# A change to a kernel

A Trainium2 kernel in Tile for eight cores. Each change is traced through the code before it is run; then its result is given, and at the end why.

## The inputs

From the reference program:

~~~python
D_MODEL = 1024
BATCH = 1
SEQ = 2048
DEPTH = 1
HEAD_DIM = 64
N_ATTN_HEADS = 8
N_KV_HEADS = 2
N_GMLP_GROUPS = 8
GMLP_GROUP_DIM = 64
ATTN_WIDTH = N_ATTN_HEADS * HEAD_DIM
KV_WIDTH = N_KV_HEADS * HEAD_DIM
GMLP_WIDTH = N_GMLP_GROUPS * GMLP_GROUP_DIM
MIX_WIDTH = ATTN_WIDTH + GMLP_WIDTH
IN_WIDTH = ATTN_WIDTH + 2 * KV_WIDTH + 2 * GMLP_WIDTH
WINDOW = 128
BLOCK = 128
CHUNK = 128
N_BUCKETS = 32
MAX_DISTANCE = 128
D_FF = -(-8 * D_MODEL // (3 * 256)) * 256
ALPHA = (2 * DEPTH) ** 0.25
BETA = (8 * DEPTH) ** -0.25
LN_EPS = 1e-5
NEG_INF = -1e30
kernel_name = "hymba_gmlp_swa_sink_deepnorm_adaln"
_first_inputs = setup_float32
_narrow_inputs = setup_float32
~~~

The reference program's inputs, by name, type and shape, before any split over the cores:

~~~text
x: bfloat16 [1, 2048, 1024]
c: bfloat16 [1, 1024]
rel_bias: bfloat16 [32, 8]
w_ada: bfloat16 [1, 1024, 6144]
b_ada: bfloat16 [1, 6144]
w_in: bfloat16 [1, 1024, 1792]
b_in: bfloat16 [1, 1792]
attn_sinks: bfloat16 [1, 8]
gmlp_ln_g: bfloat16 [1, 512]
gmlp_ln_b: bfloat16 [1, 512]
gmlp_w_s: bfloat16 [1, 8, 128, 128]
gmlp_b_s: bfloat16 [1, 8, 128]
attn_out_g: bfloat16 [1, 512]
gmlp_out_g: bfloat16 [1, 512]
w_out: bfloat16 [1, 1024, 1024]
ln1_g: bfloat16 [1, 1024]
ln1_b: bfloat16 [1, 1024]
w_gate_up: bfloat16 [1, 1024, 5632]
w_down: bfloat16 [1, 2816, 1024]
ln2_g: bfloat16 [1, 1024]
ln2_b: bfloat16 [1, 1024]
~~~

## The kernel

This version passes the check below.

~~~python
import math
import numpy as np
import ml_dtypes
import concourse.bass as bass
import concourse.tile as tile
from concourse import mybir
from concourse.libnrt import ArmIdentity
from concourse.replica_groups import get_dma_mask_from_physical
BF = mybir.dt.bfloat16
F32 = mybir.dt.float32
ALU = mybir.AluOpType
ACT = mybir.ActivationFunctionType
AX = mybir.AxisListType
D = 1024
KC = 8
FF = 2816
NF = 22
ALPHA = 2.0 ** 0.25
EPS = 1e-5
NEG = -1e30
GROUPS = [list(range(8))]
LOGICAL = {a.logical: a for a in (ArmIdentity(k, n=128) for k in range(128))}
CORES = ("core_a", "core_b", "hbm")
def input_shard_spec():
    return {"c": (None, CORES), "w_ada": (None, CORES, None)}
def _bucket(n):
    n = np.maximum(np.asarray(n), 0)
    nf = np.maximum(n, 16).astype(np.float32)
    large = 16 + (np.log(nf / np.float32(16)) / math.log(8.0) * 16).astype(np.int32)
    large = np.minimum(large, 31)
    return np.where(n < 16, n, large)
def _consts():
    bf = ml_dtypes.bfloat16
    sq = np.zeros((128, 256), np.float32)
    sq[:, 0:128] = np.eye(128)
    sq[:, 128:256] = np.triu(np.ones((128, 128)))
    small = np.zeros((40, 384 + 512 + 4 + 512), np.float32)
    for k in range(384):
        d = k - 127
        small[_bucket(d) if 0 <= d < 128 else 32, k] = 1.0
    for g in range(8):
        small[g, 384 + g * 64 : 384 + (g + 1) * 64] = 1.0
        small[32 + g, 384 + g * 64 : 384 + (g + 1) * 64] = 1.0
    for r in range(36):
        small[r, 896 + r % 4] = 1.0
        small[r, 900 + (r % 4) * 128 : 900 + (r % 4 + 1) * 128] = 1.0
    small[36, 898:900] = 1.0
    halo = np.zeros((8, 1), np.float32)
    halo[0, 0] = NEG
    return sq.astype(bf), small.astype(bf), halo
def kernel(tc, ins, outs):
    nc = tc.nc
    out = outs[0]
    sq_np, small_np, halo_np = _consts()
    sq_d = nc.inline_tensor(sq_np, name="csq")
    small_d = nc.inline_tensor(small_np, name="csmall")
    halo_d = nc.inline_tensor(halo_np, name="chalo")
    def row(name, lo=0, n=None):
        a = ins[name][0:1, :]
        return a if n is None else a[:, lo : lo + n]
    def dap(name, off, ap):
        return bass.AP(ins[name], off, ap)
    SYNC = mybir.DependencyInfo(mybir.DependencyClass.Sync, mybir.DependencyReason.DATA)
    def after(inst, gate):
        tc.add_manual_dep(inst.ins, gate.ins.name, SYNC, reason="load order")
        return inst
    bulk = []
    def load(dst, src, gate=None, depth=3):
        d = nc.sync.dma_start(out=dst, in_=src)
        if gate is not None:
            after(d, gate)
        elif len(bulk) >= depth:
            after(d, bulk[-depth])
        bulk.append(d)
        return d
    with (
        tc.tile_pool(name="pers", bufs=1) as pp,
        tc.tile_pool(name="wg", bufs=8) as pwg,
        tc.tile_pool(name="wo", bufs=1) as pwo,
        tc.tile_pool(name="zz", bufs=2) as pz,
        tc.tile_pool(name="sm", bufs=2) as psm,
        tc.tile_pool(name="ps", bufs=8, space=bass.MemoryType.PSUM) as pps,
        tc.tile_pool(name="dr", bufs=1, space=bass.MemoryType.DRAM) as pdr,
        tc.manual_schedule(),
    ):
        def bank(dt=F32, n=None, name="bank"):
            return pps.tile([128, n or (512 if dt == F32 else 1024)], dt, name=name, tag="bank")
        early = tc.tile_pool(name="early", bufs=1)
        pe_ = early.__enter__()
        cT = pp.tile([128, 1], BF, name="cT")
        nc.sync.dma_start(out=cT[:], in_=dap("c", 0, [[1, 128], [1, 1]]))
        wadaA = pwg.tile([128, 2048], BF, name="wadaA", tag="wgu")
        nc.scalar.dma_start(out=wadaA[:], in_=ins["w_ada"][0, :, 0:2048])
        brow = pp.tile([33, 1024], BF, name="brow")
        nc.scalar.dma_start(out=brow[0:33:32, :], in_=dap("b_in", 768, [[0, 2], [1, 1024]]))
        sq = pp.tile([128, 256], BF, name="sq")
        nc.scalar.dma_start(out=sq[:], in_=sq_d[:, :])
        ident = sq[:, 0:128]
        triu = sq[:, 128:256]
        small = pp.tile([40, 1412], BF, name="small")
        sc = pp.tile([128, 1], BF, name="sc")
        nc.scalar.activation(sc[:], cT[:], ACT.Silu)
        pid = nc.sync.partition_id()
        own = pid * 256
        x = pp.tile([128, 2, 1024], BF, name="x")
        nc.sync.dma_start(out=x[:], in_=ins["x"][0, bass.ds(own, 256), :].rearrange("(b p) d -> p b d", p=128))
        nc.sync.dma_start(out=small[:], in_=small_d[:, :])
        recvA = pp.tile([37, 512], BF, name="recvA")
        nc.vector.memset(recvA[32:37, :], 1.0)
        recvB = [pp.tile([36, 512], BF, name=f"recvB{i}") for i in range(2)]
        nc.sync.dma_start(out=recvA[32:36, :], in_=dap("b_ada", 0, [[512, 4], [1, 512]]))
        ws = pwg.tile([128, 8, 128], BF, name="ws", tag="wgu")
        rel = pp.tile([33, 8], BF, name="rel")
        ones = pp.tile([33, 128], BF, name="ones")
        scr = pp.tile([128, 32], BF, name="scr")
        mhalf = pp.tile([128, 8], F32, name="mhalf")
        nc.vector.memset(mhalf[:], -0.5)
        warm_act = pp.tile([128, 8], BF, name="warm_act")
        nc.vector.memset(rel[32:33, :], NEG)
        nc.vector.memset(ones[:], 1.0)
        nc.sync.dma_start(out=rel[0:32, :], in_=ins["rel_bias"][:, :])
        bq = pp.tile([128, 6], BF, name="bq")
        nc.vector.tensor_copy(scr[:], sc[:].to_broadcast([128, 32]))
        def ada_mm(src):
            p = bank(name="ada")
            for j in range(4):
                nc.tensor.matmul(p[32 * j : 32 * j + 32, :], scr[:], src[:, 512 * j : 512 * j + 512],
                                 start=True, stop=True, tile_position=(0, 32 * j))
            return p
        modA = pe_.tile([128, 512], BF, name="modA")
        pA = [bank(name="ada") for _ in range(2)]
        for h in range(2):
            for j in range(4):
                nc.tensor.matmul(pA[h][32 * j : 32 * j + 32, 0:256], scr[:], wadaA[:, 512 * j + 256 * h : 512 * j + 256 * h + 256],
                                 start=True, stop=True, tile_position=(0, 32 * j))
        nc.vector.tensor_copy(modA[:, 0:256], pA[0][:, 0:256])
        gateA = nc.scalar.activation(modA[:, 256:512], pA[1][:, 0:256], ACT.Copy)
        with tc.collective(replica_groups=GROUPS, shared_outs=[recvA[0:32, :]], sems=1) as cc:
            (s0,) = cc.sems
            inc = cc.remote_dma_broadcast_einops(recvA[0:32, :], modA[0:128:32, :], remote_sem=s0,
                                                 repeat="R j f -> S (R j) f")
            cc.wait_inc(s0, inc, acquire=[recvA[0:32, :]])
        kvT = pe_.tile([128, 3, 256], BF, name="kvT")
        collB = tc.collective(replica_groups=GROUPS, shared_outs=[recvB[0][0:32], recvB[1][0:32], kvT[:, 0]], sems=3)
        ccB = collB.__enter__()
        winv = ins["w_in"][0].rearrange("(k p) n -> p k n", p=128)
        win = pe_.tile([128, KC, 1792], BF, name="win")
        wadaB = pwg.tile([128, 2, 2048], BF, name="wadaB", tag="wgu")
        wadaBv = ins["w_ada"][0, :, 2048:6144].rearrange("p (s n) -> p s n", s=2)
        wo = pwo.tile([128, KC, 1024], BF, name="wo", tag="wo")
        H0, H1 = slice(0, 4), slice(4, 8)
        load(win[:, :, 512:768], winv[:, :, 512:768], gate=gateA)
        nc.sync.dma_start(out=bq[:, 4:6], in_=dap("b_in", 512, [[1, 128], [128, 2]]))
        load(win[:, H0, 1280:1792], winv[:, H0, 1280:1792])
        load(win[:, H1, 1280:1792], winv[:, H1, 1280:1792])
        nc.sync.dma_start(out=bq[0:64, 0:4], in_=dap("b_in", 0, [[1, 64], [64, 4]]))
        nc.sync.dma_start(out=bq[64:128, 0:4], in_=dap("b_in", 256, [[1, 64], [64, 4]]))
        hT = pe_.tile([128, KC, 256], BF, name="hT")
        def x_transpose(b):
            p = bank(BF, name="xTp")
            src = x[:, b, :]
            for k in range(KC):
                nc.tensor.transpose(p[:, k * 128 : (k + 1) * 128], src[:, k * 128 : (k + 1) * 128], ident)
            return p
        def modulate(eng, dst, src, k):
            if eng is nc.scalar:
                nc.scalar.activation(dst, src, ACT.Identity, scale=mA[:, 8 + k : 9 + k], bias=mA[:, k : k + 1])
            else:
                nc.vector.tensor_scalar(dst, src, mA[:, 8 + k : 9 + k], mA[:, k : k + 1], ALU.mult, ALU.add)
        def warm(n):
            p = bank(name="warm")
            for _ in range(n):
                nc.tensor.matmul(p[:, 0:256], ident, sq[:], start=True, stop=True)
        def bias_pair(what):
            ps = [bank(name="pg") for _ in range(2)]
            for b in range(2):
                nc.tensor.matmul(ps[b][:], ones[32 * b : 32 * b + 1, :], brow[32 * b : 32 * b + 1, what * 512 : what * 512 + 512],
                                 start=True, stop=False, tile_position=(32 * b, 0))
            return ps
        pgv = bias_pair(1)
        warm(4)
        pxt = [x_transpose(b) for b in range(2)]
        pm = bank(name="pmA")
        pmv = pm[:, 0:16].rearrange("p (i j) -> p i j", i=4)
        for i in range(4):
            nc.tensor.matmul(pmv[:, i, :], recvA[:, i * 128 : (i + 1) * 128], small[0:37, 896:900], start=True, stop=True)
        mA = pp.tile([128, 16], F32, name="mA")
        pmr = pm[:, 0:16].rearrange("p (i j) -> p j i", i=4)
        mAv = mA[:].rearrange("p (j i) -> p j i", j=4)
        nc.vector.tensor_copy(mAv[:], pmr[:])
        for k in range(KC):
            ks = slice(k * 128, (k + 1) * 128)
            modulate(nc.vector, hT[:, k, 0:128], pxt[0][:, ks], k)
            if k < 6:
                modulate(nc.scalar, hT[:, k, 128:256], pxt[1][:, ks], k)
        for k in (6, 7):
            modulate(nc.vector, hT[:, k, 128:256], pxt[1][:, k * 128 : k * 128 + 128], k)
        pb = bank(name="pbias")
        nc.tensor.matmul(pb[0:8, 0:384], rel[:], small[0:33, 0:384], start=True, stop=True)
        eb = pp.tile([8, 384], BF, name="eb")
        nc.vector.tensor_copy(eb[:], pb[0:8, 0:384])
        warm(1)
        edr = pdr.tile([8, 384], BF, name="edr")
        bkf = pp.tile([128, 2], F32, name="bkf")
        load(win[:, H0, 0:512], winv[:, H0, 0:512])
        nc.sync.dma_start(out=edr[:], in_=eb[:])
        hmask = pp.tile([128, 1], F32, name="hmask")
        nc.sync.dma_start(out=hmask[:], in_=halo_d[bass.ds(pid, 1), :].to_broadcast([128, 1]))
        sink = pp.tile([128, 8], BF, name="sink")
        nc.sync.dma_start(out=sink[:], in_=dap("attn_sinks", 0, [[0, 128], [1, 8]]))
        load(win[:, H1, 0:512], winv[:, H1, 0:512])
        bias = pe_.tile([128, 8, 3, 128], BF, name="bias")
        edr_ap = edr[:]
        nc.sync.dma_start(out=bias[:, :, 0:2, :], in_=bass.AP(edr_ap.tensor, edr_ap.offset, [[1, 128], [384, 8], [1, 256]]))
        load(wadaB[:, 0, :], wadaBv[:, 0, :])
        load(win[:, H0, 768:1280], winv[:, H0, 768:1280])
        bs = pp.tile([40, 128], BF, name="bs")
        lng = pp.tile([128, 2, 512], BF, name="lng")
        og = pp.tile([128, 8], BF, name="og")
        nc.sync.dma_start(out=recvB[0][32:36, :], in_=dap("b_ada", 2048, [[512, 4], [1, 512]]))
        def late_loads(gB):
            load(win[:, H1, 768:1280], winv[:, H1, 768:1280], gate=gB)
            nc.sync.dma_start(out=lng[:, 0, :], in_=dap("gmlp_ln_g", 0, [[0, 128], [1, 512]]))
            nc.sync.dma_start(out=lng[:, 1, :], in_=dap("gmlp_ln_b", 0, [[0, 128], [1, 512]]))
            nc.sync.dma_start(out=ws[:], in_=ins["gmlp_w_s"][0].rearrange("g t s -> t g s"))
            load(wo[:, 0:2, :], wov[:, 0:2, :])
            nc.sync.dma_start(out=og[:, 0:4], in_=dap("attn_out_g", 0, [[1, 128], [128, 4]]))
            nc.sync.dma_start(out=og[:, 4:8], in_=dap("gmlp_out_g", 0, [[1, 128], [128, 4]]))
            for o in (0, 32):
                nc.sync.dma_start(out=bs[o : o + 8, :], in_=ins["gmlp_b_s"][0])
            load(wo[:, 2:4, :], wov[:, 2:4, :])
            load(wadaB[:, 1, :], wadaBv[:, 1, :])
            nc.sync.dma_start(out=recvB[1][32:36, :], in_=dap("b_ada", 4096, [[512, 4], [1, 512]]))
            load(wo[:, 4:6, :], wov[:, 4:6, :])
        def late_loads2(gB):
            load(wo[:, 6:8, :], wov[:, 6:8, :], gate=gB)
            nc.sync.dma_start(out=l1c[:, 0, :], in_=dap("ln1_g", 0, [[1, 128], [128, 8]]))
            nc.sync.dma_start(out=l1c[:, 1, :], in_=dap("ln1_b", 0, [[1, 128], [128, 8]]))
            for g in range(8):
                load_wgu(pwg, g, tag="wgu")
                if g == 3:
                    load_rows("ln1_g", "ln1_b")
        wov = ins["w_out"][0].rearrange("(k p) n -> p k n", p=128)
        l1c = pp.tile([128, 2, 8], BF, name="l1c")
        wguv = ins["w_gate_up"][0].rearrange("(k p) n -> p k n", p=128)
        wgu = []
        def load_wgu(pool, g, **kw):
            t = pool.tile([128, KC, 512], BF, name=f"wgu{g}", **kw)
            load(t[:, :, 0:256], wguv[:, :, g * 256 : (g + 1) * 256])
            load(t[:, :, 256:512], wguv[:, :, FF + g * 256 : FF + (g + 1) * 256])
            wgu.append(t)
        lnb = {}
        def load_rows(*names):
            for nm in names:
                lnb[nm] = pp.tile([128, 1024], BF, name="bc_" + nm)
                nc.sync.dma_start(out=lnb[nm][:], in_=dap(nm, 0, [[0, 128], [1, 1024]]))
        def rsqrt(dst, src, eps, scale=None):
            n = src.shape[-1]
            t = psm.tile([128, 8], F32, name="rs", tag="rs")
            if scale is None:
                nc.vector.tensor_scalar(t[:, 0:n], src, eps, None, ALU.add)
            else:
                nc.vector.tensor_scalar(t[:, 0:n], src, scale, eps, ALU.mult, ALU.add)
            nc.gpsimd.tensor_tensor(dst, t[:, 0:n], mhalf[:, 0:n], ALU.pow)
        def proj_g(b, what, p, ks=range(KC)):
            lo = 768 + what * 512
            for k in ks:
                nc.tensor.matmul(p[:], hT[:, k, b * 128 : (b + 1) * 128], win[:, k, lo : lo + 512],
                                 start=False, stop=(k == KC - 1))
            return p
        def gelu(b, what, p):
            t = pe_.tile([128, 512], BF, name=f"gel{b}{what}")
            nc.scalar.activation(t[:], p[:], ACT.Gelu_apprx_tanh)
            return t
        def g3(t):
            return t[:].rearrange("p (g c) -> p g c", g=8)
        def bc64(t):
            return t[:].unsqueeze(2).to_broadcast([128, 8, 64])
        def gmlp_center(b, gv):
            gsum = psm.tile([128, 8], F32, name="gsum", tag="gsum")
            nc.vector.tensor_reduce(gsum[:], g3(gv), AX.X, ALU.add)
            mean = psm.tile([128, 8], F32, name="mean", tag="mean")
            nc.vector.tensor_scalar(mean[:], gsum[:], 1.0 / 64, None, ALU.mult)
            vn = pe_.tile([128, 512], BF, name=f"vn{b}")
            nc.gpsimd.tensor_tensor(g3(vn), g3(gv), bc64(mean), ALU.subtract)
            sqv = pe_.tile([128, 512], BF, name=f"sqv{b}")
            nc.gpsimd.tensor_tensor(sqv[:], vn[:], vn[:], ALU.mult)
            return vn, sqv
        def gmlp_rstd(vn, sqv):
            gvar = psm.tile([128, 8], F32, name="gvar", tag="gvar")
            nc.vector.tensor_reduce(gvar[:], g3(sqv), AX.X, ALU.add)
            grs = psm.tile([128, 8], F32, name="grs", tag="grs")
            rsqrt(grs[:], gvar[:], EPS, 1.0 / 64)
            return vn, grs
        def gmlp_affine(vn, grs):
            nc.gpsimd.tensor_tensor(g3(vn), g3(vn), bc64(grs), ALU.mult)
            nc.gpsimd.tensor_tensor(vn[:], vn[:], lng[:, 0, :], ALU.mult)
            nc.gpsimd.tensor_tensor(vn[:], vn[:], lng[:, 1, :], ALU.add)
        nc.vector.tensor_copy(bkf[:], bq[:, 4:6])
        pkv = [bank(name="pkv") for _ in range(2)]
        for k in range(KC):
            for w in range(2):
                nc.tensor.matmul(pkv[w][:, 0:256], win[:, k, 512 + w * 128 : 640 + w * 128], hT[:, k, :],
                                 start=(k == 0), stop=(k == KC - 1))
        nc.vector.tensor_scalar(kvT[:, 1:3, 0:128], pkv[0][:, 0:256].rearrange("p (b t) -> p b t", b=2), bkf[:, 0:1], None, ALU.add)
        nc.scalar.activation(kvT[:, 1:3, 128:256], pkv[1][:, 0:256].rearrange("p (b t) -> p b t", b=2),
                             ACT.Identity, bias=bkf[:, 1:2])
        nc.scalar.activation(warm_act[:], mhalf[:], ACT.Gelu_apprx_tanh)
        v = pe_.tile([128, 3, 2, 65], BF, name="v")
        nc.gpsimd.memset(v[:, :, :, 64:65], 1.0)
        for arm in tc.SwitchCoreId([mybir.EngineType.Pool], n=128):
            rank = arm.logical % 8
            nxt, prv = (LOGICAL[arm.logical - rank + (rank + d) % 8] for d in (1, 7))
            ccB.remote_dma(kvT[:, 0], kvT[:, 2], remote_sem=ccB.sems[2], pid=nxt.pa.pnc, routing_id=nxt.pa.rid,
                           dma_engine_mask=get_dma_mask_from_physical(arm.pa.phys, nxt.pa.phys))
            ccB.wait_inc(ccB.sems[2], get_dma_mask_from_physical(prv.pa.phys, arm.pa.phys).bit_count(), acquire=[kvT[:, 0]])
        for b in range(2):
            proj_g(b, 1, pgv[b])
        vb = [gelu(b, 1, pgv[b]) for b in range(2)]
        nc.scalar.activation(warm_act[:], mhalf[:], ACT.Exp)
        def v_transpose():
            p = bank(BF, name="vtp")
            for b in range(3):
                nc.tensor.transpose(p[:, b * 128 : (b + 1) * 128], kvT[:, b, 128:256], ident)
            return p
        def v_evac(p):
            nc.scalar.activation(v[:, :, :, 0:64], p[:, 0:384].rearrange("p (b g c) -> p b g c", b=3, g=2), ACT.Copy)
        nsink = pp.tile([128, 8], F32, name="nsink")
        bqf = pp.tile([128, 4], F32, name="bqf")
        nc.vector.tensor_scalar(bqf[:], bq[:, 0:4], 0.125, None, ALU.mult)
        vc = [gmlp_center(b, vb[b]) for b in range(2)]
        nc.vector.tensor_scalar(nsink[:].rearrange("p (i g u) -> p g i u", g=2, i=2),
                                sink[:].rearrange("p (g i u) -> p g i u", g=2, i=2), -1.0, None, ALU.mult)
        ogf = pp.tile([128, 8], F32, name="ogf")
        qT = pe_.tile([128, 4, 256], BF, name="qT")
        def proj_q(i):
            p = bank(name="pq")
            for k in range(KC):
                for g in range(2):
                    c = (i + 4 * g) * 64
                    nc.tensor.matmul(p[64 * g : 64 * g + 64, 0:256], win[:, k, c : c + 64], hT[:, k, :],
                                     start=(k == 0), stop=(k == KC - 1), tile_position=(0, 64 * g))
            nc.scalar.activation(qT[:, i, :], p[:, 0:256], ACT.Identity, bias=bqf[:, i : i + 1], scale=0.125)
        gbc = pp.tile([128, 2, 1024], BF, name="gbc")
        modB = pe_.tile([128, 2, 512], BF, name="modB")
        def ada_b(s):
            p = ada_mm(wadaB[:, s, :])
            gB = nc.scalar.activation(modB[:, s, :], p[:], ACT.Copy)
            inc = ccB.remote_dma_broadcast_einops(recvB[s][0:32], modB[0:128:32, s, :], remote_sem=ccB.sems[s],
                                                  repeat="R j f -> S (R j) f")
            ccB.wait_inc(ccB.sems[s], inc, acquire=[recvB[s][0:32]])
            if s == 1:
                collB.__exit__(None, None, None)
            return gB
        def gate_rows(w, s, j0, eng):
            for h in range(2):
                p = bank(name="pgb")
                nc.tensor.matmul(p[:], small[0:36, 900 + (j0 + h) * 128 : 1028 + (j0 + h) * 128], recvB[s][:, :],
                                 start=True, stop=True)
                dst = gbc[:, w, h * 512 : (h + 1) * 512]
                if eng is nc.vector:
                    nc.vector.tensor_scalar(dst, p[:], 1.0 / ALPHA, None, ALU.mult)
                else:
                    nc.scalar.activation(dst, p[:], ACT.Copy, scale=1.0 / ALPHA)
        def fold(eng, k):
            eng.tensor_tensor(wo[:, k, :], wo[:, k, :], gbc[:, 0, :], ALU.mult)
        def columns2():
            pm = bank(name="pmB")
            pmv = pm[:, 0:32].rearrange("p (s i j) -> p s i j", s=2, i=4)
            for s in range(2):
                for i in range(4):
                    nc.tensor.matmul(pmv[:, s, i, :], recvB[s][:, i * 128 : (i + 1) * 128], small[0:36, 896:900], start=True, stop=True)
            return pm
        def columns2_out(pm):
            mB = pp.tile([128, 16], F32, name="mB")
            pmr = pm[:, 0:32].rearrange("p (s i j) -> p s j i", s=2, i=4)
            nc.vector.tensor_copy(mB[:, 0:8].rearrange("p (j i) -> p j i", j=2), pmr[:, 0, 2:4, :])
            nc.vector.tensor_scalar(mB[:, 8:16].rearrange("p (j i) -> p j i", j=2), pmr[:, 1, 0:2, :], 1.0, None, ALU.add)
            ab = pp.tile([128, 2, 8], F32, name="ab")
            nc.vector.tensor_tensor(ab[:, 0, :], l1c[:, 0, :], mB[:, 8:16], ALU.mult)
            nc.vector.tensor_tensor(ab[:, 1, :], l1c[:, 1, :], mB[:, 8:16], ALU.mult)
            nc.vector.tensor_tensor(ab[:, 1, :], ab[:, 1, :], mB[:, 0:8], ALU.add)
            return ab
        att = [dict(), dict()]
        def qk(b, i2):
            a = att[b]
            pts = a[i2] = [bank(name="lgA"), bank(name="lgB")]
            for u in range(2):
                i = i2 * 2 + u
                for half in range(2):
                    lo = 64 * half
                    nc.tensor.matmul(pts[half][:, u * 256 : (u + 1) * 256], qT[lo : lo + 64, i, b * 128 : (b + 1) * 128],
                                     kvT[lo : lo + 64, b : b + 2, 0:128], start=True, stop=True,
                                     tile_position=(lo, 0))
        def row_max(b, i2):
            a = att[b]
            pts = a[i2]
            if i2 == 0:
                for nm in ("rmax", "negm"):
                    a[nm] = psm.tile([128, 8], F32, name=nm, tag=nm)
                a["P"] = pe_.tile([128, 8, 256], BF, name=f"P{b}")
            rmax, negm = a["rmax"], a["negm"]
            bt = bias[:, :, 2::-2, ::-1] if b == 0 else bias[:, :, 1::-1, ::-1]
            for u in range(2):
                for half in range(2):
                    h, n = i2 * 2 + u + 4 * half, i2 * 4 + half * 2 + u
                    sl = pts[half][:, u * 256 : (u + 1) * 256].rearrange("p (s j) -> p s j", s=2)
                    nc.vector.tensor_tensor_reduce(sl, sl, bt[:, h], 1.0, NEG, ALU.add, ALU.max, rmax[:, n : n + 1])
            ns = slice(i2 * 4, i2 * 4 + 4)
            nc.vector.scalar_tensor_tensor(negm[:, ns], rmax[:, ns], -1.0, nsink[:, ns], ALU.mult, ALU.min)
        def exps(b, i2, halves=(0, 1)):
            a = att[b]
            pts = a[i2]
            for half in halves:
                for u in range(2):
                    h, n = i2 * 2 + u + 4 * half, i2 * 4 + half * 2 + u
                    nc.scalar.activation(a["P"][:, h, :], pts[half][:, u * 256 : (u + 1) * 256], ACT.Exp,
                                         bias=a["negm"][:, n : n + 1])
        def sink_exp(b):
            a = att[b]
            a["es"] = psm.tile([128, 8], F32, name="es", tag="es")
            def nat(t):
                return t[:].rearrange("p (i g u) -> p g i u", g=2, i=2)
            nc.vector.tensor_tensor(a["es"][:].rearrange("p (g i u) -> p g i u", g=2, i=2), nat(a["negm"]), nat(nsink), ALU.subtract)
            nc.scalar.activation(a["es"][:], a["es"][:], ACT.Exp)
        ORDER = [0, 1, 4, 5, 2, 3, 6, 7]
        def p_transpose(b, q4, eng):
            a = att[b]
            if q4 == 0:
                a["PT"] = pe_.tile([128, 8, 2, 128], BF, name=f"PT{b}")
            p = bank(BF, name="ptp")
            for n, h in enumerate(ORDER[q4 * 4 : q4 * 4 + 4]):
                for half in range(2):
                    o = (n * 2 + half) * 128
                    nc.tensor.transpose(p[:, o : o + 128], a["P"][:, h, half * 128 : (half + 1) * 128], ident)
            dst = a["PT"][:, q4 * 4 : q4 * 4 + 4].rearrange("p a b c -> p (a b c)")
            if eng is nc.vector:
                nc.vector.tensor_copy(dst, p[:])
            else:
                nc.scalar.activation(dst, p[:], ACT.Copy)
        def pv(b):
            pv_mm(b)
            return pv_out(b)
        def pv_mm(b):
            a = att[b]
            po = a["po"] = [bank(name="po") for _ in range(2)]
            for n, h in enumerate(ORDER):
                for half in range(2):
                    nc.tensor.matmul(po[h // 4][:, (h % 4) * 65 : (h % 4) * 65 + 65], a["PT"][:, n, half, :],
                                     v[:, b + half, h // 4, :], start=(half == 0), stop=(half == 1))
        def pv_out(b, between=None):
            a = att[b]
            po = a["po"]
            at = pe_.tile([128, 512], BF, name=f"at{b}")
            rinv = psm.tile([128, 8], F32, name="rinv", tag="rinv")
            pos = [po[g][:, 0:260].rearrange("p (h d) -> p h d", h=4) for g in range(2)]
            for g in range(2):
                nc.vector.tensor_tensor(rinv[:, g * 4 : g * 4 + 4], pos[g][:, :, 64], a["es"][:, g * 4 : g * 4 + 4], ALU.add)
            nc.vector.reciprocal(rinv[:], rinv[:])
            if between is not None:
                between()
            for g in range(2):
                nc.vector.tensor_tensor(g3(at)[:, g * 4 : g * 4 + 4], pos[g][:, :, 0:64],
                                        rinv[:, g * 4 : g * 4 + 4].unsqueeze(2).to_broadcast([128, 4, 64]), ALU.mult)
            return at
        wsT = pe_.tile([128, 8, 128], BF, name="wsT")
        mT = [pe_.tile([128, KC, 128], BF, name=f"mT{b}") for b in range(2)]
        junk = pe_.tile([128, 512], BF, name="junk")
        def square(w, t):
            ssq = psm.tile([128, 1], F32, name="ssq", tag=f"ssq{w}")
            nc.scalar.activation(junk[:], t[:], ACT.Square, accum_out=ssq[:])
            return ssq
        def rms_of(w, ssq):
            rms = psm.tile([128, 1], F32, name="rms", tag=f"rms{w}")
            rsqrt(rms[:], ssq[:], 512 * EPS)
            return rms
        def mix_scale(t, rms):
            nc.vector.tensor_scalar(t[:], t[:], rms[:], None, ALU.mult)
        def mix_T(b, w, t):
            p = [bank(BF, name="mtp") for _ in range(2)]
            for k in range(4):
                nc.tensor.transpose(p[k % 2][:, k * 128 : (k + 1) * 128], t[:, k * 128 : (k + 1) * 128], ident)
            return p
        def mix_evac(b, w, p):
            for k in range(4):
                kk = w * 4 + k
                srcp = p[k % 2][:, k * 128 : (k + 1) * 128]
                if k % 2:
                    nc.scalar.activation(mT[b][:, kk, :], srcp, ACT.Copy, scale=ogf[:, kk : kk + 1])
                else:
                    nc.vector.tensor_scalar(mT[b][:, kk, :], srcp, ogf[:, kk : kk + 1], None, ALU.mult)
        def mix_bias():
            ps = [bank(name="pmix") for _ in range(2)]
            for b in range(2):
                nc.tensor.matmul(ps[b][:], bs[32 * b : 32 * b + 8, :], small[32 * b : 32 * b + 8, 384:896], start=True, stop=True,
                                 tile_position=(32 * b, 0), skip_group_check=True)
            return ps
        def gmlp_mix(b, pg):
            vn = vg[b][0]
            for g in range(8):
                nc.tensor.matmul(pg[:, g * 64 : (g + 1) * 64], wsT[:, g, :], vn[:, g * 64 : (g + 1) * 64],
                                 start=False, stop=True, skip_group_check=True)
            return pg
        def gate(b, pg):
            gm = pe_.tile([128, 512], BF, name=f"gm{b}")
            nc.vector.tensor_tensor(gm[:], pg[:], ub[b][:], ALU.mult)
            return gm
        def ws_T():
            pws = bank(BF, name="wsp")
            for g in range(8):
                nc.tensor.transpose(pws[:, g * 128 : (g + 1) * 128], ws[:, g, :], ident)
            return pws
        def mask_ws(pws):
            nc.vector.tensor_tensor(wsT[:], pws[:].rearrange("p (g t) -> p g t", g=8),
                                    triu.unsqueeze(1).to_broadcast([128, 8, 128]), ALU.mult)
        h2T = pp.tile([128, KC, 256], BF, name="h2T")
        x1 = x
        def stats(b, pz2, h):
            if h == 0:
                sts[b] = psm.tile([128, 2, 6], F32, name="st", tag="st")
            nc.vector.bn_stats(sts[b][:, h, :], pz2[h][:])
        sts = {}
        def normalize(b, pz2, dst):
            st = sts[b]
            mv = psm.tile([128, 2], F32, name="mv", tag="mv")
            nc.vector.bn_aggr(mv[:], st[:].rearrange("p a b -> p (a b)"))
            rstd = psm.tile([128, 1], F32, name="rstd", tag="rstd")
            rsqrt(rstd[:], mv[:, 1:2], EPS / ALPHA ** 2)
            nmr = psm.tile([128, 1], F32, name="nmr", tag="nmr")
            nc.vector.scalar_tensor_tensor(nmr[:], mv[:, 0:1], -1.0, rstd[:], ALU.mult, ALU.mult)
            nc.scalar.activation(dst[:, 0:512], pz2[0][:], ACT.Identity, scale=rstd[:], bias=nmr[:])
            nc.vector.tensor_scalar(dst[:, 512:1024], pz2[1][:], mv[:, 0:1], rstd[:], ALU.subtract, ALU.mult)
        def outproj(b, ks, pz2, stop, halves=(0, 1)):
            for h in halves:
                hs = slice(h * 512, (h + 1) * 512)
                if not ks:
                    nc.tensor.matmul(pz2[h][:], ident, x[:, b, hs], start=True, stop=False)
                for k in ks:
                    nc.tensor.matmul(pz2[h][:], mT[b][:, k, :], wo[:, k, hs], start=False, stop=stop and k == ks[-1])
        def ln1(b, pz2):
            n1 = pz.tile([128, 1024], BF, name="n1", tag="n1")
            normalize(b, pz2, n1)
            return n1
        def ln1_T(b, n1):
            p = [bank(BF, name="h2p", n=256) for _ in range(4)]
            for k in range(KC):
                srcp = p[k // 2][:, (k % 2) * 128 : (k % 2 + 1) * 128]
                nc.tensor.transpose(srcp, n1[:, k * 128 : (k + 1) * 128], ident)
            for k in (0, 2, 1, 3, 4, 6, 5, 7):
                dst = h2T[:, k, b * 128 : (b + 1) * 128]
                srcp = p[k // 2][:, (k % 2) * 128 : (k % 2 + 1) * 128]
                if k & 2:
                    nc.scalar.activation(dst, srcp, ACT.Identity, bias=ab[:, 1, k : k + 1], scale=ab[:, 0, k : k + 1])
                else:
                    nc.vector.tensor_scalar(dst, srcp, ab[:, 0, k : k + 1], ab[:, 1, k : k + 1], ALU.mult, ALU.add)
        def residual(b, n1):
            nc.gpsimd.tensor_tensor(x1[:, b, :], n1[:], lnb["ln1_g"][:], ALU.mult)
            nc.gpsimd.tensor_tensor(x1[:, b, :], x1[:, b, :], lnb["ln1_b"][:], ALU.add)
        GM, AT = (4, 5, 6, 7), (0, 1, 2, 3)
        nc.scalar.activation(bias[:, :, 2, :], bias[:, :, 1, :], ACT.Identity, bias=hmask[:])
        proj_q(0)
        proj_q(1)
        qk(1, 0)
        row_max(1, 0)
        exps(1, 0, (0,))
        vg = [gmlp_rstd(*vc[0]), gmlp_rstd(*vc[1])]
        late_loads(ada_b(0))
        proj_q(2)
        gmlp_affine(*vg[0])
        gmlp_affine(*vg[1])
        qk(0, 0)
        proj_q(3)
        exps(1, 0, (1,))
        row_max(0, 0)
        pvt = v_transpose()
        exps(0, 0)
        qk(0, 1)
        v_evac(pvt)
        row_max(0, 1)
        qk(1, 1)
        exps(0, 1)
        row_max(1, 1)
        sink_exp(0)
        pu = bias_pair(0)
        proj_g(0, 0, pu[0])
        pws = ws_T()
        mask_ws(pws)
        exps(1, 1)
        gate_rows(0, 0, 0, nc.scalar)
        sink_exp(1)
        fold(nc.gpsimd, 0)
        p_transpose(0, 0, nc.vector)
        p_transpose(1, 0, nc.scalar)
        p_transpose(0, 1, nc.vector)
        for k in (2, 3, 5, 4):
            fold(nc.vector, k)
        nc.vector.tensor_scalar(ogf[:], og[:], math.sqrt(512.0), None, ALU.mult)
        fold(nc.gpsimd, 1)
        late_loads2(ada_b(1))
        proj_g(1, 0, pu[1])
        ub = [gelu(b, 0, pu[b]) for b in range(2)]
        at0 = pv(0)
        sqa0 = square(0, at0)
        p_transpose(1, 1, nc.vector)
        rmsa0 = rms_of(0, sqa0)
        fold(nc.gpsimd, 6)
        pgm = mix_bias()
        pg0 = gmlp_mix(0, pgm[0])
        gm0 = gate(0, pg0)
        sqg0 = square(1, gm0)
        pg1 = gmlp_mix(1, pgm[1])
        mix_scale(at0, rmsa0)
        def between():
            mix_evac(0, 0, mix_T(0, 0, at0))
            rms.append(rms_of(1, sqg0))
        rms = []
        z0 = [bank(name=f"z0{h}") for h in range(2)]
        pv_mm(1)
        outproj(0, (), z0, False)
        pm2 = columns2()
        at1 = pv_out(1, between)
        sqa1 = square(0, at1)
        gm1 = gate(1, pg1)
        sqg1 = square(1, gm1)
        mix_scale(gm0, rms[0])
        outproj(0, AT, z0, False)
        rmsa1 = rms_of(0, sqa1)
        mix_evac(0, 1, mix_T(0, 1, gm0))
        z1 = [bank(name=f"z1{h}") for h in range(2)]
        outproj(1, (), z1, False)
        rmsg1 = rms_of(1, sqg1)
        fold(nc.vector, 7)
        mix_scale(at1, rmsa1)
        outproj(0, GM, z0, True, (0,))
        stats(0, z0, 0)
        mix_scale(gm1, rmsg1)
        mix_evac(1, 0, mix_T(1, 0, at1))
        outproj(0, GM, z0, True, (1,))
        stats(0, z0, 1)
        mix_evac(1, 1, mix_T(1, 1, gm1))
        nc.scalar.activation(warm_act[:], mhalf[:], ACT.Silu)
        n10 = ln1(0, z0)
        ab = columns2_out(pm2)
        outproj(1, AT, z1, False)
        outproj(1, GM, z1, True, (0,))
        ln1_T(0, n10)
        outproj(1, GM, z1, True, (1,))
        stats(1, z1, 0)
        stats(1, z1, 1)
        early.__exit__(None, None, None)
        with tc.tile_pool(name="late", bufs=1, reuse_waits="tile") as pl:
            for g in range(8, 11):
                load_wgu(pl, g)
            wd = pl.tile([128, NF, 1024], BF, name="wd")
            wdv = ins["w_down"][0].rearrange("(f p) n -> p f n", p=128)
            for f in range(0, NF, 2):
                load(wd[:, f : f + 2, :], wdv[:, f : f + 2, :])
            actT = pl.tile([128, NF, 256], BF, name="actT")
            def ffn(f, lo, hi):
                n = hi - lo
                t = wgu[f // 2]
                o = (f % 2) * 128
                p = bank(name="pgu")
                for w in range(2):
                    for k in range(KC):
                        nc.tensor.matmul(p[:, w * n : (w + 1) * n], t[:, k, w * 256 + o : w * 256 + o + 128],
                                         h2T[:, k, lo:hi], start=(k == 0), stop=(k == KC - 1))
                sg = psm.tile([128, 256], BF, name="sg", tag="sg")
                nc.scalar.activation(sg[:, 0:n], p[:, 0:n], ACT.Silu)
                nc.vector.tensor_tensor(actT[:, f, lo:hi], sg[:, 0:n], p[:, n : 2 * n], ALU.mult)
            NB0 = 5
            n11 = ln1(1, z1)
            residual(0, n10)
            residual(1, n11)
            for f in range(NB0):
                ffn(f, 0, 128)
                if f == 2:
                    ln1_T(1, n11)
            for f in range(NB0):
                ffn(f, 128, 256)
            for f in range(NB0, NF):
                ffn(f, 0, 256)
                if f == 8:
                    gate_rows(1, 1, 2, nc.scalar)
                if f >= 13:
                    for c in range((f - 13) * 22 // 9, (f - 12) * 22 // 9):
                        nc.vector.tensor_tensor(wd[:, c, :], wd[:, c, :], gbc[:, 1, :], ALU.mult)
            comb = {}
            for n in (64, 32):
                T = 128 // n
                c = comb[n] = pp.tile([128, 128], F32, name=f"comb{n}")
                nc.vector.tensor_tensor(c[:, 0:n], ident[:, 0:n], ident[:, n : 2 * n], ALU.add)
                for q in range(2, T):
                    nc.vector.tensor_tensor(c[:, 0:n], c[:, 0:n], ident[:, q * n : (q + 1) * n], ALU.add)
                nc.vector.tensor_scalar(c[:, 0:n], c[:, 0:n], 1.0 / T, None, ALU.mult)
            SUBS = ((0, 64), (64, 64), (128, 64), (192, 32), (224, 32))
            evs = [pwg.tile([128, 8, 1024 * n // 128], BF, name=f"ev{o}", tag="wgu") for o, n in SUBS]
            affine = {}
            for n in (64, 32):
                w = 1024 * n // 128
                t = affine[n] = pwg.tile([128, 2, w], BF, name=f"aff{n}", tag="wgu")
                for a, nm in enumerate(("ln2_g", "ln2_b")):
                    nc.sync.dma_start(out=t[:, a, :], in_=dap(nm, 0, [[w, 128 // n], [0, n], [1, w]]))
            xr = {}
            for si in range(2):
                o, n = SUBS[si]
                w = 1024 * n // 128
                xr[si] = pl.tile([128, w], BF, name=f"xr{o}")
                for q in range(128 // n):
                    nc.sync.dma_start(out=xr[si][q * n : (q + 1) * n, :], in_=x1[o % 128 : o % 128 + n, o // 128, q * w : (q + 1) * w])
            def store(t, token, n, r0, r1):
                w = 1024 * n // 128
                for q in range(128 // n):
                    nc.sync.dma_start(out=bass.AP(out, (token + 256 * r0) * 1024 + q * w, [[1024, n], [256 * 1024, r1 - r0], [1, w]]),
                                      in_=t[q * n : (q + 1) * n, r0:r1])
            def send(cc, sem, t, token, n):
                w = 1024 * n // 128
                for arm in tc.SwitchCoreId([mybir.EngineType.Pool, mybir.EngineType.SP], n=128):
                    rank = arm.logical % 8
                    if rank:
                        dst = LOGICAL[arm.logical - rank]
                        mask = get_dma_mask_from_physical(arm.pa.phys, dst.pa.phys)
                        cc.remote_dma(t[:, rank, :], t[:, 0, :], remote_sem=sem, pid=dst.pa.pnc,
                                      routing_id=dst.pa.rid, dma_engine_mask=mask)
                    else:
                        cc.wait_entry_barrier(synchronizes=[])
                        inc = 0
                        for r in range(1, 8):
                            peer = LOGICAL[arm.logical + r]
                            inc += get_dma_mask_from_physical(peer.pa.phys, arm.pa.phys).bit_count()
                        cc.wait_inc(sem, inc, acquire=[t[:, 1:8, :]])
                        store(t, token, n, 0, 8)
            with tc.collective(replica_groups=GROUPS, shared_outs=[e[:] for e in evs], sems=len(SUBS)) as cc:
                pzs = {}
                def down(si, f0, f1):
                    o, n = SUBS[si]
                    w = 1024 * n // 128
                    if f0 <= 0 and si not in pzs:
                        pzs[si] = bank(name=f"pe{o}")
                    first = 0 if si in xr else -1
                    for f in range(max(f0, first), f1):
                        for q in range(128 // n):
                            cs = slice(q * w, (q + 1) * w)
                            if f < 0:
                                st_, mv_ = ident[:, o % 128 : o % 128 + n], x1[:, o // 128, cs]
                            else:
                                st_, mv_ = actT[:, f, o : o + n], wd[:, f, cs]
                            nc.tensor.matmul(pzs[si][q * n : (q + 1) * n, 0:w], st_, mv_, start=(f == first), stop=(f == NF - 1),
                                             tile_position=(0, q * n))
                def finish(si):
                    o, n = SUBS[si]
                    w = 1024 * n // 128
                    zz = pzs[si][:, 0:w]
                    if si in xr:
                        z = psm.tile([128, 512], F32, name="z1", tag="z1")
                        nc.vector.tensor_tensor(z[:, 0:w], zz, xr[si][:], ALU.add)
                        zz = z[:, 0:w]
                    st = psm.tile([128, 6], F32, name="st1", tag="st1")
                    nc.vector.bn_stats(st[:], zz)
                    mv = psm.tile([128, 2], F32, name="mv1", tag="mv1")
                    nc.vector.bn_aggr(mv[:], st[:])
                    nc.vector.scalar_tensor_tensor(mv[:, 1:2], mv[:, 0:1], mv[:, 0:1], mv[:, 1:2], ALU.mult, ALU.add)
                    pc = bank(name="pc")
                    for q in range(128 // n):
                        nc.tensor.matmul(pc[q * n : (q + 1) * n, 0:2], comb[n][:, 0:n], mv[:], start=True, stop=True,
                                         tile_position=(0, q * n))
                    ms = psm.tile([128, 4], F32, name="ms1", tag="ms1")
                    nc.vector.tensor_copy(ms[:, 0:2], pc[:, 0:2])
                    nc.vector.scalar_tensor_tensor(ms[:, 2:3], ms[:, 0:1], -1.0, ms[:, 0:1], ALU.mult, ALU.mult)
                    nc.vector.tensor_scalar(ms[:, 2:3], ms[:, 2:3], ms[:, 1:2], EPS / ALPHA ** 2, ALU.add, ALU.add)
                    nc.gpsimd.tensor_tensor(ms[:, 3:4], ms[:, 2:3], mhalf[:, 0:1], ALU.pow)
                    t = psm.tile([128, 512], F32, name="t1", tag="t1")
                    nc.vector.scalar_tensor_tensor(t[:, 0:w], zz, ms[:, 0:1], affine[n][:, 0, :], ALU.subtract, ALU.mult)
                    nc.vector.scalar_tensor_tensor(evs[si][:, 0, :], t[:, 0:w], ms[:, 3:4], affine[n][:, 1, :], ALU.mult, ALU.add)
                    send(cc, cc.sems[si], evs[si], o, n)
                down(0, -1, NF)
                for si in range(1, len(SUBS)):
                    fin = {(64, 64): 9, (64, 32): 10, (32, 32): 10}[SUBS[si - 1][1], SUBS[si][1]]
                    down(si, -1, fin)
                    finish(si - 1)
                    down(si, fin, NF)
                finish(len(SUBS) - 1)
~~~

## The check

Each version is built for the chip and then run in the instruction-level simulator with its race detector on. The run must end, and the outputs must be finite and agree with the reference within bounds. A version can fail by a data race, a semaphore race, a deadlock, NaN or inf, wrong values, a read of memory that it has not written, or a refusal by the build. The simulator fills memory that was never written with NaN and refuses most reads of bytes that still belong to an earlier tile. Tile gives a tile its slot at its first write; tiles of one tag take their slots in the order in which the code first writes them, while other ready work may be reordered; a deadlock over slots is found when the kernel is built.

## Change 1, to the kernel above

~~~diff
--- before.py
+++ after.py
@@ -203,12 +203,12 @@
         edr = pdr.tile([8, 384], BF, name="edr")
         bkf = pp.tile([128, 2], F32, name="bkf")
         load(win[:, H0, 0:512], winv[:, H0, 0:512])
+        load(win[:, H1, 0:512], winv[:, H1, 0:512])
         nc.sync.dma_start(out=edr[:], in_=eb[:])
         hmask = pp.tile([128, 1], F32, name="hmask")
         nc.sync.dma_start(out=hmask[:], in_=halo_d[bass.ds(pid, 1), :].to_broadcast([128, 1]))
         sink = pp.tile([128, 8], BF, name="sink")
         nc.sync.dma_start(out=sink[:], in_=dap("attn_sinks", 0, [[0, 128], [1, 8]]))
-        load(win[:, H1, 0:512], winv[:, H1, 0:512])
         bias = pe_.tile([128, 8, 3, 128], BF, name="bias")
         edr_ap = edr[:]
         nc.sync.dma_start(out=bias[:, :, 0:2, :], in_=bass.AP(edr_ap.tensor, edr_ap.offset, [[1, 128], [384, 8], [1, 256]]))
@@ -218,22 +218,22 @@
         lng = pp.tile([128, 2, 512], BF, name="lng")
         og = pp.tile([128, 8], BF, name="og")
         nc.sync.dma_start(out=recvB[0][32:36, :], in_=dap("b_ada", 2048, [[512, 4], [1, 512]]))
+        nc.sync.dma_start(out=lng[:, 0, :], in_=dap("gmlp_ln_g", 0, [[0, 128], [1, 512]]))
+        nc.sync.dma_start(out=lng[:, 1, :], in_=dap("gmlp_ln_b", 0, [[0, 128], [1, 512]]))
         def late_loads(gB):
             load(win[:, H1, 768:1280], winv[:, H1, 768:1280], gate=gB)
-            nc.sync.dma_start(out=lng[:, 0, :], in_=dap("gmlp_ln_g", 0, [[0, 128], [1, 512]]))
-            nc.sync.dma_start(out=lng[:, 1, :], in_=dap("gmlp_ln_b", 0, [[0, 128], [1, 512]]))
             nc.sync.dma_start(out=ws[:], in_=ins["gmlp_w_s"][0].rearrange("g t s -> t g s"))
-            load(wo[:, 0:2, :], wov[:, 0:2, :])
+            load(wo[:, 2:4, :], wov[:, 2:4, :])
             nc.sync.dma_start(out=og[:, 0:4], in_=dap("attn_out_g", 0, [[1, 128], [128, 4]]))
             nc.sync.dma_start(out=og[:, 4:8], in_=dap("gmlp_out_g", 0, [[1, 128], [128, 4]]))
             for o in (0, 32):
                 nc.sync.dma_start(out=bs[o : o + 8, :], in_=ins["gmlp_b_s"][0])
-            load(wo[:, 2:4, :], wov[:, 2:4, :])
             load(wadaB[:, 1, :], wadaBv[:, 1, :])
             nc.sync.dma_start(out=recvB[1][32:36, :], in_=dap("b_ada", 4096, [[512, 4], [1, 512]]))
-            load(wo[:, 4:6, :], wov[:, 4:6, :])
+            load(wo[:, 0:2, :], wov[:, 0:2, :])
         def late_loads2(gB):
-            load(wo[:, 6:8, :], wov[:, 6:8, :], gate=gB)
+            load(wo[:, 4:6, :], wov[:, 4:6, :], gate=gB)
+            load(wo[:, 6:8, :], wov[:, 6:8, :])
             nc.sync.dma_start(out=l1c[:, 0, :], in_=dap("ln1_g", 0, [[1, 128], [128, 8]]))
             nc.sync.dma_start(out=l1c[:, 1, :], in_=dap("ln1_b", 0, [[1, 128], [128, 8]]))
             for g in range(8):
@@ -282,9 +282,9 @@
             mean = psm.tile([128, 8], F32, name="mean", tag="mean")
             nc.vector.tensor_scalar(mean[:], gsum[:], 1.0 / 64, None, ALU.mult)
             vn = pe_.tile([128, 512], BF, name=f"vn{b}")
-            nc.gpsimd.tensor_tensor(g3(vn), g3(gv), bc64(mean), ALU.subtract)
+            nc.vector.tensor_tensor(g3(vn), g3(gv), bc64(mean), ALU.subtract)
             sqv = pe_.tile([128, 512], BF, name=f"sqv{b}")
-            nc.gpsimd.tensor_tensor(sqv[:], vn[:], vn[:], ALU.mult)
+            nc.vector.tensor_tensor(sqv[:], vn[:], vn[:], ALU.mult)
             return vn, sqv
         def gmlp_rstd(vn, sqv):
             gvar = psm.tile([128, 8], F32, name="gvar", tag="gvar")
@@ -557,15 +557,16 @@
             nc.gpsimd.tensor_tensor(x1[:, b, :], n1[:], lnb["ln1_g"][:], ALU.mult)
             nc.gpsimd.tensor_tensor(x1[:, b, :], x1[:, b, :], lnb["ln1_b"][:], ALU.add)
         GM, AT = (4, 5, 6, 7), (0, 1, 2, 3)
-        nc.scalar.activation(bias[:, :, 2, :], bias[:, :, 1, :], ACT.Identity, bias=hmask[:])
+        nc.gpsimd.tensor_scalar(bias[:, :, 2, :], bias[:, :, 1, :], hmask[:], None, ALU.add)
         proj_q(0)
         proj_q(1)
         qk(1, 0)
+        vg = [gmlp_rstd(*vc[0])]
         row_max(1, 0)
+        proj_q(2)
+        late_loads(ada_b(0))
         exps(1, 0, (0,))
-        vg = [gmlp_rstd(*vc[0]), gmlp_rstd(*vc[1])]
-        late_loads(ada_b(0))
-        proj_q(2)
+        vg.append(gmlp_rstd(*vc[1]))
         gmlp_affine(*vg[0])
         gmlp_affine(*vg[1])
         qk(0, 0)
@@ -592,11 +593,13 @@
         p_transpose(0, 0, nc.vector)
         p_transpose(1, 0, nc.scalar)
         p_transpose(0, 1, nc.vector)
-        for k in (2, 3, 5, 4):
+        for k in (2, 3):
             fold(nc.vector, k)
         nc.vector.tensor_scalar(ogf[:], og[:], math.sqrt(512.0), None, ALU.mult)
         fold(nc.gpsimd, 1)
         late_loads2(ada_b(1))
+        for k in (5, 4):
+            fold(nc.vector, k)
         proj_g(1, 0, pu[1])
         ub = [gelu(b, 0, pu[b]) for b in range(2)]
         at0 = pv(0)
~~~

### Trace

1. The hunks in order.
 - Hunk 1: the load of `win[:, H1, 0:512]` moves ahead of the `edr`, `hmask` and `sink` transfers on the sync queue.
 - Hunk 2: both `lng` loads leave `late_loads` and are issued before it. `wo[:, 2:4]` is loaded first in `late_loads` and `wo[:, 0:2]` last. `wo[:, 4:6]` becomes the gated first load of `late_loads2`, followed by an ungated `6:8`.
 - Hunk 3: the two `gmlp_center` products go from Pool to Vector (`gv`, `mean`, `vn`, `sqv`).
 - Hunk 4: the halo row `bias[:, :, 2, :]` goes from Scalar to Pool. `proj_q(2)` and `ada_b(0)` move before `exps(1, 0, (0,))`. `gmlp_rstd` is split around `ada_b(0)`. The tag "bank" and the small tags are touched.
 - Hunk 5: `fold` of 5 and 4 moves after `late_loads2(ada_b(1))`.

2. Hunk 1. `load` chains on `bulk[-depth]`. The bulk sequence before the change is kv columns, two v halves, H0 0:512, H1 0:512, `wadaB` 0, H0 768:1280. The moved call crosses only transfers that are not in `bulk`, so the list is the same. H1 0:512 still waits for the first v half, three back. `edr` still precedes the `bias` load, which reads it, and both are tracked tiles. Nothing that the load needs is produced from `edr`, so the sync queue gains no cycle.

3. Hunk 2, `lng`. The tile is made by `lng = pp.tile(...)` just above the new transfers. `pp` has one buffer per name, so no earlier tile must release it. Its readers are the two last lines of `gmlp_affine`, which are traced later. The transfers are absent from `bulk`, and no gate is lost that protected bytes.

4. Hunk 2, the order of `wo`. Could a fold be traced before its load, so that it reads unwritten memory or its product is overwritten? `late_loads` writes rows 2:4 and 0:2. The folds after it and before `late_loads2` are 0 (Pool), 2 and 3 (Vector), and 1 (Pool), all covered. Folds 5 and 4 now stand after `late_loads2`, which writes 4:6; fold 6 on Pool and fold 7 on Vector come later still. `outproj(0, AT, ...)` and the GM calls follow every fold of their rows: fold 7 precedes `outproj(0, GM, z0, True, (0,))`. Had 5 and 4 stayed put, they would have read rows not yet loaded; the last hunk closes that.

5. Do the new gates make a cycle? In `late_loads`, bulk runs …, `wadaB` 0, H0 768, H1 768 (gated), wo 2:4, `wadaB` 1, wo 0:2. wo 2:4 waits for `wadaB` 0, `wadaB` 1 for H0 768, wo 0:2 for H1 768. All are issued earlier. In `late_loads2`, wo 4:6 waits on `gB`, the Scalar copy into `modB[:, 1, :]`. That copy needs `ada_mm(wadaB[:, 1, :])`, whose load was issued in `late_loads`. wo 6:8 waits for `wadaB` 1. Each edge points backwards.

6. Folds 5 and 4 now hold Vector until wo 4:6 lands. Does `gB` need any later Vector work? The PE reaches `ada_mm` after three `p_transpose` calls. Their Vector evacuations (0,0) and (0,1) are traced before the folds; (1,0) is Scalar. Scalar before the copy holds `exps(1, 1)`, `gate_rows`, `sink_exp(1)`; of their inputs, `negm` and the subtraction are earlier Vector work. So Vector waits only on things that do not wait on it. Pool before the second broadcast holds folds 0 and 1, which need wo 0:2 and `gbc` from `recvB[0]`; wo 0:2 depends on no Pool work after them.

7. Hunk 3. Operands `gv` bf16, `mean` fp32 with a stepped broadcast, output bf16, all SBUF from partition 0, so the two-input quadrant hazard in the Trainium skill's page "VectorE: DVE Perf Modes" does not arise. That page also warns that same-engine read-after-write needs a wait. Here `vn`, `sqv` and `gvar` chain on Vector through tracked tiles, and the dependency tracking emits those waits. Similar mixed broadcasts on Vector appear in `pv_out`.

8. Hunk 4, the Pool op. `bias` and `hmask` are SBUF tiles, so the PSUM ban in the Trainium skill's "GPSIMD Engine Reference" is not met. `hmask` is a [128, 1] fp32 per-partition scalar, and in and out are bf16 [128, 8, 128]. Is the form accepted on Pool? The Trainium skill does not list `tensor_scalar` with a pointer scalar for Pool specifically, so a little doubt stays. Numerically, on rank 0 the sum is at most about -2e30 in size, finite in bf16; on other ranks it adds 0. The writer of row 1 is the `bias` transfer, and of `hmask` its own transfer, both earlier. The readers of row 2 are `row_max(0, ·)`, through `2::-2`, traced later than the write. `row_max(1, 0)` uses rows 1 and 0, and reading row 1 beside Pool's read is harmless.

9. Pool order. After `wait_inc` on `sems[2]` come the halo add, `pow` of group 0, the broadcast and its wait on `sems[0]`, then `pow` of group 1. Could Pool wait for a peer that waits for it? Every core sends on `sems[0]` before its own wait. The send needs `modB`, which needs `scr`, `wadaB` and a bank, none from Pool work traced after it. `pow` of group 1 is not needed by the send. Semaphores and counts in `ccB` are unchanged: `sems[2]`, `sems[0]`, `sems[1]` in the same order.

10. Banks. The first writes are now pq, pq, lgA, lgB, pq, ada, then qk(0,0). When ada is written, the live tiles are lgA, lgB and perhaps pq: 4 of 8. The next two lg tiles make at most 6, and `proj_q(3)` 7, even if nothing is released. Scalar now runs the `proj_q(2)` evacuation, the `modB` copy, then `exps(1, 0, (0,))`; neither of the first two needs the exps. lgA's release comes later, yet before anything needs its slot. At the second ada, both `pu` tiles are live as before and the others are evacuated by earlier instructions. Folds take no bank.

11. Small tiles. `gvar`, `grs`, `gsum`, `mean` each have two tiles for two slots. Tag `rs` takes groups 0 and 1, then `rms_of` later, whose slot frees once `pow` of group 0 has read it. `vg` is a list with one entry, then `append`; `gmlp_affine(*vg[1])` and `gmlp_mix` follow the append. `sink` feeds `nsink`, issued ahead of it as before. The "wgu" first-write order is still wadaA, wadaB, ws, wgu0 and on.

12. Weighing. No read precedes its writer and no wait closes a cycle. The riskiest access is the fold of rows 4 and 5, closed by its place after `late_loads2(ada_b(1))`. The next is the Pool halo add, with legal memories and tracked operands. The remaining doubt is its operand form. The forecast is a pass.

Verdict before the run: it passes the check (chance of passing: 88 in 100).

### Result

The version passed the check.

## Why change 1 passed

A near version read memory that it had not written, or went out of bounds:

~~~text
concourse.bass_interp.WorkerFailure: Worker process crashed during simulation: 1 (exit code 1), 2 (exit code 1), 3 (exit code 1), 4 (exit code 1), 6 (exit code 1), 7 (exit code 1), 8 (exit code 1)
Worker 1 raised RuntimeError: Attempt to read data for sbuf tensor wo_175 (id: 27) accessed memory that's uninitialized
(The other workers' errors are in this exception's `raised`, and on stderr.)
~~~

From that version to this one:

~~~diff
--- before.py
+++ after.py
@@ -594,9 +594,11 @@
         p_transpose(1, 0, nc.scalar)
         p_transpose(0, 1, nc.vector)
-        for k in (2, 3, 5, 4):
+        for k in (2, 3):
             fold(nc.vector, k)
         nc.vector.tensor_scalar(ogf[:], og[:], math.sqrt(512.0), None, ALU.mult)
         fold(nc.gpsimd, 1)
         late_loads2(ada_b(1))
+        for k in (5, 4):
+            fold(nc.vector, k)
         proj_g(1, 0, pu[1])
         ub = [gelu(b, 0, pu[b]) for b in range(2)]
~~~

Folds 5 and 4 could most easily have broken. `fold` reads and rewrites `wo[:, k, :]` in place, and Change 1 moves the load of `wo[:, 4:6, :]` out of `late_loads` into `late_loads2`. The version stays right because `for k in (5, 4):` now stands after `late_loads2(ada_b(1))`, so the load is traced first and the fold waits for it.

The near version keeps `for k in (2, 3, 5, 4):` ahead of that call. At that point only `wo[:, 2:4]` and `wo[:, 0:2]` have a traced load. The fold of row 5 then has no earlier writer to depend on and reads unwritten bytes. The message says this of `wo_175`: "uninitialized". It names no instruction; that fold 5 met it first is likely. The only lines that differ between the two versions are these folds.

The rule comes from the code and the message: a dependency runs from a write to a read that is traced after it, and the simulator refuses a Vector read of SBUF bytes never written. In the kernel before Change 1, the load of `wo[:, 4:6, :]` at the end of `late_loads` protected the same early folds.

The new place does not stall either. The gate of the 4:6 load is the `modB` copy, which needs no Vector work traced after it.

The trace in hindsight. The forecast was right. Step 4 decided it: "Had 5 and 4 stayed put, they would have read rows not yet loaded", which is the near version's failure. Step 6 closed the stall that the move could have caused.

Step 9 is false where it speaks of Pool order "After `wait_inc` on `sems[2]`" and of "the broadcast and its wait on `sems[0]`". By default `wait_inc` executes nothing and holds no engine; this core's later accesses to `kvT[:, 0]` and `recvB[0][0:32]` wait. Its finding of no cycle stands.

The load chain of steps 2 and 5 recounts correctly. Step 8 left open whether Pool accepts `tensor_scalar` with `hmask[:]`; build and simulator accepted it, and the chip was not run.

To carry over. When a load is moved to a later helper, list every in-place reader of those rows and check that each is traced after the new load. Check too that the load's new gate needs nothing behind those readers on their engine.
